# A change to a kernel

A Trainium2 kernel in raw Bass. Each change is traced through the code before it is run; then its result is given, and at the end why.

## The inputs

From the reference program:

~~~python
D_MODEL = 1024
BATCH = 1
SEQ = 512
DEPTH = 2
DEC_BATCH = 8
DEC_SEQ = 4
PAST_LEN = 1024
PAGE_SIZE = 128
M_HEADS = 4
M_HEAD_DIM = D_MODEL // 8
M_WIDTH = M_HEADS * M_HEAD_DIM
CONV_WIDTH = 4
M_CHUNK = 64
A_HEAD_DIM = 64
A_HEADS = (D_MODEL // 2) // A_HEAD_DIM
A_KV_HEADS = A_HEADS // 2
A_GROUP = A_HEADS // A_KV_HEADS
A_WIDTH = A_HEADS * A_HEAD_DIM
A_KV_WIDTH = A_KV_HEADS * A_HEAD_DIM
IDX_HEADS = 8
IDX_DIM = 64
TOPK_MAX = 256
Q_BLOCK = 128
ROPE_THETA = 10000.0
D_FF = ((8 * D_MODEL // 3 + 255) // 256) * 256
NORM_EPS = 1e-6
PROJ_SPLITS = (M_WIDTH, M_WIDTH, M_WIDTH, M_WIDTH, M_HEADS, M_HEADS,
               A_WIDTH, A_KV_WIDTH, A_KV_WIDTH, IDX_HEADS * IDX_DIM, IDX_DIM, IDX_HEADS)
D_IN = sum(PROJ_SPLITS)
MIX_WIDTH = M_WIDTH + A_WIDTH
kernel_name = "hybrid_mlstm_dsa_decoder_step"
_drawn_inputs = setup_inputs
def setup_inputs(seed: int = 0) -> dict:
    key = jax.random.key(seed)
    ks = jax.random.split(key, 24)
    n_pages = PAST_LEN // PAGE_SIZE
    n_used = DEC_BATCH * n_pages
    n_pool = n_used + n_used // 4
    def nrm(k, shape, scale=1.0):
        return scale * jax.random.normal(k, shape, jnp.float32)
    page_table = jax.random.permutation(ks[5], n_pool)[:n_used].reshape(DEC_BATCH, n_pages).astype(jnp.int32)
    b_gate = jnp.concatenate([nrm(ks[13], (DEPTH, M_HEADS), 0.1),
                              3.0 + nrm(ks[14], (DEPTH, M_HEADS), 0.5)], axis=-1)
    return {
        "x_prompt": nrm(ks[0], (BATCH, SEQ, D_MODEL)),
        "x_sample": nrm(ks[1], (DEC_BATCH, DEC_SEQ, D_MODEL)),
        "cache_k": nrm(ks[2], (DEPTH, n_pool, PAGE_SIZE, A_KV_HEADS, A_HEAD_DIM)),
        "cache_v": nrm(ks[3], (DEPTH, n_pool, PAGE_SIZE, A_KV_HEADS, A_HEAD_DIM)),
        "cache_kidx": nrm(ks[4], (DEPTH, n_pool, PAGE_SIZE, IDX_DIM)),
        "page_table": page_table,
        "state_C": nrm(ks[6], (DEPTH, DEC_BATCH, M_HEADS, M_HEAD_DIM, M_HEAD_DIM), 0.1),
        "state_n": nrm(ks[7], (DEPTH, DEC_BATCH, M_HEADS, M_HEAD_DIM), 0.1),
        "state_m": nrm(ks[8], (DEPTH, DEC_BATCH, M_HEADS)),
        "state_conv": nrm(ks[9], (DEPTH, DEC_BATCH, CONV_WIDTH - 1, 2 * M_WIDTH)),
        "g_mix": 1.0 + nrm(ks[10], (DEPTH, D_MODEL), 0.1),
        "w_in": nrm(ks[11], (DEPTH, D_MODEL, D_IN), D_MODEL ** -0.5),
        "conv_w": nrm(ks[12], (DEPTH, CONV_WIDTH, 2 * M_WIDTH), CONV_WIDTH ** -0.5),
        "b_gate": b_gate,
        "g_mout": 1.0 + nrm(ks[15], (DEPTH, M_WIDTH), 0.1),
        "g_q": 1.0 + nrm(ks[16], (DEPTH, A_HEAD_DIM), 0.1),
        "g_k": 1.0 + nrm(ks[17], (DEPTH, A_HEAD_DIM), 0.1),
        "w_out": nrm(ks[18], (DEPTH, MIX_WIDTH, D_MODEL), MIX_WIDTH ** -0.5),
        "g_ffn": 1.0 + nrm(ks[19], (DEPTH, D_MODEL), 0.1),
        "w_gate_up": nrm(ks[20], (DEPTH, D_MODEL, 2 * D_FF), D_MODEL ** -0.5),
        "w_down": nrm(ks[21], (DEPTH, D_FF, D_MODEL), D_FF ** -0.5),
    }
def setup_inputs(seed=0):
    import zlib
    import numpy as np
    out = dict(_drawn_inputs(seed))
    spreads = {}
    factors = {'g_q': 2.869}
    for name, (base, spread) in spreads.items():
        noise = np.random.default_rng([zlib.crc32(name.encode()), seed]).standard_normal(out[name].shape)
        drawn = base * np.exp(spread * noise) if base else spread * noise
        out[name] = __import__('jax').numpy.asarray(drawn.astype(out[name].dtype))
    for name, factor in factors.items():
        out[name] = (out[name] * factor).astype(out[name].dtype)
    return out
~~~

## The kernel

This version passes the check below. Parts that the changes do not touch are left out, as marked.

~~~python
from contextlib import ExitStack
import concourse.bass as bass
from concourse import mybir
F32 = mybir.dt.float32
F32R = mybir.dt.float32r
I32 = mybir.dt.int32
ACT = mybir.ActivationFunctionType
ALU = mybir.AluOpType
AX = mybir.AxisListType
P = 128
D = 1024
KT = D // P
SEQ = 512
DB, DT = 8, 4
NS = DB * DT
T = SEQ + NS
HALF = T // 2
DEPTH = 2
PAGE = 128
PAGES = 8
PAST = PAGE * PAGES
CONV_ROW = 568
POOL = DB * PAGES * 5 // 4
MH = 4
KVH, QH, IH, HD = 4, 8, 8, 64
DFF = 2816
FT = DFF // P
EPS = 1e-6
NEG = -1e30
# ... lines 30 to 36 stand in the diff
MQ, MK, MV, MO, MI, AQ, AK, IQ, IK = 0, 512, 1024, 1536, 2048, 2056, 2568, 3080, 3592
SLABS = ([("small", 0, 80)]
         + [("tok", c, 512) for c in (IQ, AQ, AK, MV, MO)]
         + [("conv", MQ, 512), ("conv", MK, 512)]
         + [("out", 0, 512), ("out", 512, 512)] + [("ffn", 256 * j, 256) for j in range(FT // 2)]
         + [("down", P * j, P) for j in range(KT)])
CONV0 = 1 + 5 * 5
OUT0 = CONV0 + 8
FFN0 = OUT0 + 8
DOWN0 = FFN0 + 2 * FT
SLOTS = {"small": 1, "tok": 5, "conv": 4, "out": 4, "ffn": 4, "down": 1}
CHUNK0 = 1
FEAT0 = CHUNK0 + 5 * KT
def slots_before(i):
    return sum(SLOTS[kind] for kind, _, _ in SLABS[:i])
STORES = 2 + DB + 1 + 2
CONST = [("ident", P), ("ones", P), ("cos", 160), ("sin", 160), ("bcm", NS), ("blk", DB), ("rep", 2 * P),
         ("sel", MH * P), ("newpen", NS), ("pen0", P)]
CAT = {}
NCONST = 0
for _name, _n in CONST:
    CAT[_name] = (NCONST, _n)
    NCONST += _n
def build(nc, A, O):
    ctx = ExitStack()
    with ctx:
        def sb(name, cols, rows=P, dt=F32):
            return ctx.enter_context(nc.sbuf_tensor(name, [rows, cols], dt))
        layer_semaphores = []
        def sem(name, layer=True):
# ... lines 67 to 89 left out
        s_out_done = sem("out_done")
# ... lines 91 to 110 left out
        s_kt_turned = sem("kt_turned")
# ... lines 112 to 166 left out
        s_kt_copied = sem("kt_copied")
# ... lines 168 to 170 left out
        s_s_ptc = sem("s_ptc")
# ... lines 172 to 207 left out
        s_s_turned = sem("s_turned")
# ... lines 209 to 212 left out
        s_a_turned = sem("a_turned")
        s_sample_mask = sem("sample_mask")
        s_s_logits = sem("s_logits")
# ... lines 216 to 218 left out
        s_dve_chain = sem("dve_chain")
# ... lines 220 to 239 left out
        pages = sb("pages", DB * PAGES, 1, I32)
        with ExitStack() as mixing:
            ring, proj, xn, cq, qk2, R4 = (mixing.enter_context(nc.sbuf_tensor(name, [P, cols], F32)) for name, cols in (
                ("ring", 2 * 4096),
                ("proj", 13860),
                ("xn", KT * T),
                ("cq", KT * T),
                ("qk2", KT * T),
                ("R4", 4224)))
        ring_low, h_high, x_high, x_low, w_split_even, w_split_odd = (ctx.enter_context(nc.sbuf_tensor(name, [P, cols], F32R)) for name, cols in (
            ("ring_low", 2 * 4096), ("h_high", 13860), ("x_high", KT * T), ("x_low", KT * T), ("w_split_even", KT * T), ("w_split_odd", 4096)))
        psum = ctx.enter_context(nc.psum_tensor("psum", [P, 8 * 512], F32))
        def ps(bank, n=1):
            return psum[:, 512 * bank:512 * (bank + n)]
        def const(name, rows=P):
            a, n = CAT[name]
            return con[0:rows, a:a + n]
        ident, ones = const("ident"), const("ones")
        xv = x[:, :].rearrange("p (k t) -> p k t", k=KT)
        xnv = xn[:, :].rearrange("p (k t) -> p k t", k=KT)
        sqv = cq[:, :].rearrange("p (k t) -> p k t", k=KT)
        x_spill = nc.dram_tensor("x_spill", (P, KT * T), F32).ap()
        def conv_place(m):
            return (x, 2048 + CONV_ROW * m) if m < MH else (qk2, 2048 + CONV_ROW * (m - MH))
        def conv_row(m):
            buf, at = conv_place(m)
            return buf[:, at:at + CONV_ROW]
        def conv_samples(m):
            buf, at = conv_place(m)
            return buf[:, at + 3 + SEQ:at + 571].rearrange("p (b c) -> p b c", b=DB)[:, :, 0:DT]
        g80 = proj[:, 0:400].rearrange("p (t c) -> p t c", t=5)
        qi = proj[:, 400:3600].rearrange("p (t h d) -> p t h d", t=5, h=10)
        qk = proj[:, 3600:7440].rearrange("p (t h d) -> p t h d", t=5, h=12)
        va = proj[:, 7440:8720].rearrange("p (t c) -> p t c", t=5)
        mv = proj[:, 8720:11300].rearrange("p (t h c) -> p t h c", t=5, h=MH)
        mo = proj[:, 11300:13860].rearrange("p (t c) -> p t c", t=5)
        hid = proj[:, 0:FT * T].rearrange("p (f t) -> p f t", f=FT)
        htok = proj[:, 400:2960].rearrange("p (t h d) -> p t h d", t=5, h=MH)
        kw = xn[:, 0:2560].rearrange("p (t h d) -> p t h d", t=5, h=MH)
# ... lines 279 to 285 stand in the diff
        gr = ([rawr[0:MH, T * r:T * r + T] for r in range(3)]
              + [proj[0:MH, 8720 + T * r:8720 + T * r + T] for r in range(4)])
        rm, ra = pen[0:MH, 0:T], pen[0:MH, T:2 * T]
        relu_p = R4[:, 0:1024].rearrange("p (s c) -> p s c", s=2)
        relu_s = R4[:, 0:2 * KEYS].rearrange("p (g c) -> p g c", g=2)
        ki_pages = R4[:, 2400:3424].rearrange("p (s g d) -> p s g d", s=2, g=PAGES)
        wx = R4[0:NS, 3500:3756]
        sd = [buf.rearrange("p (s t) -> p s t", s=4) for buf in (R4[:, 0:2048], ring[:, 4096:6144])]
        dtmp = R4[:, 2048:3072].rearrange("p (s t) -> p s t", s=2)
        ct = R4[:, 3072:4096].rearrange("p (s t) -> p s t", s=2)
        kmask = R4[0:NS, 3072:4096]
        wP = small[:, 0:32].rearrange("p (t h) -> p t h", t=4)
        wS = small[:, 32:96].rearrange("p (g c) -> p g c", g=2)
        qiTs = small[0:HD, 96:352].rearrange("p (b c) -> p b c", b=DB)
        kiTs = small[0:HD, 352:384]
        eps = small[:, 392:393]
        m8 = small[:, 384:392]
        mixv = xnv
        tail_rows = xn[0:27, 2560:3584]
        nrow = xn[0:DB, 3584:4096]
        c_end, n_end = R4[:, 3072:3584], R4[0:1, 3584:4096]
        sds = small[0:NS, 0:P].rearrange("p (h t) -> p h t", h=MH)
        cqs, dec_bc = small[:, P:2 * P], small[:, 256:288]
        den = small[:, 288:308].rearrange("p (t h) -> p t h", t=5)
        hss = small[:, 308:328].rearrange("p (t h) -> p t h", t=5)
        a_score = R4[:, 0:1536].rearrange("p (s c) -> p s c", s=3)
        a_pt = (R4[:, 1536:2048], kiT[:, :])
        a_neg = small[:, 328:336]
        a_sum = small[:, 336:352].rearrange("p (s h) -> p s h", s=2)
        s_stat = small[:, 352:357]
        s_rows = [proj[:, c:c + 256] for c in (12976, 13232)]
        s_q = kiT[:, :].rearrange("p (g b c) -> p g b c", g=2, b=DB)
        kTnew = small[:, 0:64].rearrange("p (g s) -> p g s", g=2)
        kTb = [proj[:, c:c + 2048].rearrange("p (g s) -> p g s", g=2) for c in (8720, 400)]
        s_prob = proj[:, 10768:11824]
        s_pt = [buf.rearrange("p (g c) -> p g c", g=9) for buf in (proj[:, 11824:12976], rawr[:, 0:1152])]
        s_value = (ps(7)[:, 0:256], ps(0)[:, 0:256])
        s_logit = (psum[:, 0:KEYS], psum[:, 3 * 512 - NS:3 * 512 - NS + KEYS])
        small_ss = rawr[:, 1024:1084].rearrange("p (t h) -> p t h", t=5)
        m0T = tiny[0:MH, 0:8]
        bgate = tiny[0:MH, 8:10]
        mrow = tiny[0:MH, 46:55]
        winter = tiny[0:MH, 10:42]
        decT = tiny[0:8, 42:46]
        acol = gcols[:, 0:60].rearrange("p (t q h) -> p t q h", t=5, q=3)
        def logit_parts(g, turned):
            c = NS * g
            return ((s_logit[g][:, c:c + 512], turned[:, :, 0:512]), (s_logit[g][:, c + 512:c + PAST], turned[:, :, 512:PAST]),
                    (s_logit[g][:, PAST * (1 - g):PAST * (1 - g) + NS], kTnew))
        def halves_of(buf):
# ... lines 336 to 342 stand in the diff
        def v_pages(b):
            return V_PLACE[b].rearrange("p (g c) -> p g c", g=PAGES)
        k_in = (s_kpage_in0, s_kpage_in1, s_kpage_in2, s_kpage_in3, s_kpage_in4, s_kpage_in5, s_kpage_in6, s_kpage_in7)
        v_in = (s_vpage_in0, s_vpage_in1, s_vpage_in2, s_vpage_in3, s_vpage_in4, s_vpage_in5, s_vpage_in6, s_vpage_in7)
        def sig(f):
            return rawr[:, T * (f % 2):T * (f % 2) + T].rearrange("p (h t) -> p h t", h=2)
        def w_part(f, part):
            w = (w_split_even if f % 2 == 0 else w_split_odd)[:, 2048 * part:2048 * part + 2048]
            return w.rearrange("p (k u c) -> p k u c", k=KT, u=2)
        xh = x_high[:, :].rearrange("p (k t) -> p k t", k=KT)
        xl = x_low[:, :].rearrange("p (k t) -> p k t", k=KT)
        rstd_ffn = pen[:, 0:T]
        hh = h_high[:, 0:FT * T].rearrange("p (f t) -> p f t", f=FT)
        def hid_low(f):
            buf, c = (x_high, T * f) if f < 8 else (x_low, T * (f - 8)) if f < 16 else (w_split_odd, T * (f - 16))
            return buf[:, c:c + T]
        def down_part(c, part):
            at = 512 * (c % 8) + 256 * part
            return w_split_even[:, at:at + 256]
        CHUNKS = FT // 2
        def slab_view(i):
            kind, _, n = SLABS[i]
            base = 4096 * (i % 2)
            nk = FT if kind == "down" else KT
            cols = 512 if kind == "ffn" else n
            return ring[:, base:base + nk * cols].rearrange("p (k n) -> p k n", k=nk)
# ... lines 369 to 375 left out
        def chunk_high(s, k):
            at = (11300 if s < 4 else 400) + 512 * (k % 4)
            return h_high[:, at:at + 512]
        def feature_high(m):
            at = 400 + 1024 * (m % 3)
            return h_high[:, at:at + 1024].rearrange("p (k n) -> p k n", k=KT)
# ... lines 382 to 386 left out
        def sync_layer(block, l):
            @block.sync
            def _(sp):
                w_in, w_out, w_gu, w_down = (A[n][bass.ds(l, 1), :, :] for n in ("w_in", "w_out", "w_gate_up", "w_down"))
                lay = bass.ds(l, 1)
                sp.dma_start(vec[0:32, :], A["conv_w"][lay, :, :].rearrange("a j (m p) -> (a j m) p", p=P)).then_inc(s_vec_in, 16)
                sp.dma_start(vec[32:40, :], A["g_mix"][lay, :].rearrange("a (k p) -> (a k) p", p=P)).then_inc(s_vec_in, 16)
                sp.dma_start(vec[40:48, :], A["g_ffn"][lay, :].rearrange("a (k p) -> (a k) p", p=P)).then_inc(s_vec_in, 16)
                sp.dma_start(vec[48:80, :], A["state_n"][lay, :, :, :].rearrange("a b h d -> (a b h) d")).then_inc(s_vec_in, 16)
                sp.dma_start(R4[0:24, 3072:4096], A["state_conv"][lay, :, :, :].rearrange("a b j c -> (a b j) c")).then_inc(s_vec_in, 16)
                def load_slab(i):
# ... lines 398 to 400 left out
                    if i >= 2:
                        sp.wait_ge(s_out_done, slots_before(i - 1))
# ... lines 403 to 411 left out
                def page(i):
                    return bass.ds(l * POOL + sp.value_load(pages[0:1, i:i + 1], min_val=0, max_val=POOL - 1), 1)
                def load_index_keys(b):
                    for g in range(PAGES):
                        src = A["cache_kidx"][page(b * PAGES + g), :, :].rearrange("a p d -> p (a d)")
# ... lines 417 to 419 left out
                sp.dma_start(pen[0:MH, 0:2 * T], A["gate_rows"][:, :]).then_inc(s_gate_in, 16)
                sp.dma_start(m0T, A["state_m"][lay, :, :].rearrange("a b h -> h (a b)"), allow_slow_non_contiguous=True).then_inc(s_gate_in, 16)
                sp.dma_start(bgate[:, 0:1], A["b_gate"][lay, 0:MH].rearrange("a h -> h a"), allow_slow_non_contiguous=True).then_inc(s_gate_in, 16)
                sp.dma_start(bgate[:, 1:2], A["b_gate"][lay, MH:2 * MH].rearrange("a h -> h a"), allow_slow_non_contiguous=True).then_inc(s_gate_in, 16)
                sp.dma_start(gqk[:, 0:HD], A["g_q"][lay, :].partition_broadcast(P).rearrange("p a n -> p (a n)")).then_inc(s_gate_in, 16)
                sp.dma_start(gqk[:, HD:2 * HD], A["g_k"][lay, :].partition_broadcast(P).rearrange("p a n -> p (a n)")).then_inc(s_gate_in, 16)
                sp.dma_start(gmout[:, :], A["g_mout"][lay, :].partition_broadcast(P).rearrange("p a n -> p (a n)")).then_inc(s_gate_in, 16)
                sp.wait_ge(s_conv_state_turned, 1)
                load_index_keys(0)
                load_index_keys(1)
                load_slab(2)
                load_slab(3)
                sp.wait_ge(s_rstd1, 1)
                sp.dma_start(x_spill, x[:, :]).then_inc(s_x_spilled, 16)
                sp.wait_ge(s_qi_roped, 1)
                sp.dma_start(O["kidx_p"][lay, 0, :, :].rearrange("a (t p) d -> p (a t) d", p=P), qi[:, 0:4, 8, :]).then_inc(s_kidx_stored, 16)
                sp.dma_start(O["kidx_s"][lay, :, :, :].rearrange("a b t d -> (a b t) d"), qi[0:NS, 4, 8, :]).then_inc(s_kidx_stored, 16)
                load_slab(4)
                load_slab(5)
                for b in range(2, DB):
                    sp.wait_ge(s_kiturn, 2 * b - 2)
                    load_index_keys(b)
                    if b == 4:
                        load_slab(6)
                load_slab(7)
                sp.wait_ge(s_out_free, 1 + 5 * 3)
                sp.dma_start(O["v_p"][lay, 0, :, :, :].rearrange("a (t p) h d -> p (a t) (h d)", p=P), va[:, 0:4, :]).then_inc(s_kv_stored, 16)
                sp.dma_start(O["v_s"][lay, :, :, :, :].rearrange("a b t h d -> (a b t) (h d)"), va[0:NS, 4, :]).then_inc(s_kv_stored, 16)
                sp.wait_ge(s_qk_ready, 1)
                sp.dma_start(O["k_p"][lay, 0, :, :, :].rearrange("a (t p) h d -> p (a t) (h d)", p=P), qk[:, 0:4, 8:12, :].rearrange("p t h d -> p t (h d)")).then_inc(s_kv_stored, 16)
                sp.dma_start(O["k_s"][lay, :, :, :, :].rearrange("a b t h d -> (a b t) (h d)"), qk[0:NS, 4, 8:12, :].rearrange("p h d -> p (h d)")).then_inc(s_kv_stored, 16)
# ... lines 451 to 474 stand in the diff
                sp.wait_ge(s_n_new, 1)
                sp.dma_start(O["n_s"][lay, :, :, :].rearrange("a b h d -> (a b) (h d)"), nrow).then_inc(s_stored, 16)
                sp.wait_ge(s_c_copied, 1)
                sp.dma_start(O["C_p"][lay, 0, :, :, :].rearrange("a h v d -> v (a h) d"), c_end.rearrange("p (h d) -> p h d", h=MH)).then_inc(s_stored, 16)
                sp.dma_start(O["n_p"][lay, 0, :, :].rearrange("a h d -> a (h d)"), n_end).then_inc(s_stored, 16)
# ... lines 480 to 502 stand in the diff
                load_slab(9)
                for i in range(10, len(SLABS)):
                    load_slab(i)
        def pool_layer(block, l):
            @block.gpsimd
            def _(pool):
                def cast_chunk(s, k):
                    if k == 0:
                        slab_arrived(pool, 1 + s)
                    if s == 4 and k == 0:
                        pool.wait_ge(s_idx_turned, 6)
                        pool.wait_ge(s_kidx_stored, 16 * 2)
                    if k >= 4:
                        pool.wait_ge(s_w_used, 7 * s + k - 3)
                    elif k == 3 and 1 <= s < 4:
                        pool.wait_ge(s_out_done, 1 + 5 * s)
                    elif 1 <= s < 4:
                        pool.wait_ge(s_w_used, 7 * (s - 1) + k + 5)
                    pool.tensor_copy(chunk_high(s, k), slab_view(1 + s)[:, k, :]).then_inc(s_w_high, 1)
                def cast_feature(m):
                    if m % 4 == 0:
                        slab_arrived(pool, 6 + m // 4)
                    if m == 0:
                        pool.wait_ge(s_w_used, 7 * 4 + 6)
                    elif m == 1:
                        pool.wait_ge(s_out_done, CONV0)
                    elif m >= 3:
                        pool.wait_ge(s_out_done, CONV0 + m - 2)
# ... lines 531 to 541 left out
                def copy_tails(m):
                    pool.wait_ge(s_out_free, CONV0 + m + 1)
# ... lines 544 to 564 left out
                for m in range(8):
                    low_feature(m)
                    if m == 2:
                        pool.wait_ge(s_out_free, CONV0)
# ... lines 569 to 584 left out
                for h in range(MH):
                    pool.tensor_tensor(c0[:, :, h, :], c0[:, :, h, :], dec_bc[:, DB * h:DB * h + DB].unsqueeze(2).broadcast_to([P, DB, P]), ALU.mult)\
# ... lines 587 to 596 left out
        def act_layer(block, l):
            @block.scalar
            def _(act):
# ... lines 600 to 604 left out
                def norm(squares, summed, rstd_ready, out):
                    for k in range(KT):
                        if squares is s_sq2:
                            act.wait_ge(s_out_free, OUT0 + k + 1)
# ... lines 609 to 613 left out
                def slot(n):
                    act.wait_ge(s_out_done, n + 1)
                    return ps(2 * (n % 2), 2)
                def token_tile(s, t, parts, func=ACT.Copy):
                    r = TILES[t][1]
                    act.wait_ge(s_out_done, 1 + 5 * s + t + 1)
# ... lines 620 to 630 left out
                def conv_silu(m):
                    act.wait_ge(s_conv_z, m + 1)
                    row, new = conv_row(m), conv_samples(m)
                    act.activation(row[:, 0:SEQ], row[:, 0:SEQ], ACT.Silu)
                    act.activation(row[:, SEQ:T].rearrange("p (b t) -> p b t", b=DB), new, ACT.Silu).then_inc(s_conv_silu, 1)
                def read_conv(m):
                    src = slot(CONV0 + m).rearrange("p (h t) -> p h t", h=2)
# ... lines 638 to 767 left out
                def head_squares(h, rows, tiles):
                    if rows == P and h >= 2:
                        act.wait_ge(s_head_squared, h - 1)
                    for t in tiles:
                        at = P * (4 * (h % 2) + t if rows == P else 8 + h)
                        ins = act.activation(rawr[0:rows, at:at + P], htok[0:rows, t, h, :], ACT.Square, accum_out=hss[0:rows, t, h:h + 1])
# ... lines 774 to 776 left out
                    d = dtmp[:, n % 2, P * (n % 4):SEQ]
                    act.activation(d, d, ACT.Exp).then_inc(s_dexp, 1)
                    if n % 4 == 3 and n >= 7:
                        act.wait_ge(s_num_read, n // 4)
                        head_squares(n // 4 - 1, P, range(4))
                act.wait_ge(s_num_read, MH)
                head_squares(MH - 1, P, range(4))
                act.wait_ge(s_num_read, MH + 1)
                for h in range(MH):
                    head_squares(h, NS, (4,))
                act.wait_ge(s_head_squared, 2 * MH)
                parts = [hss[0:rows, t, :] for rows, t in ((P, slice(0, 4)), (NS, slice(4, 5)))]
                for part in parts:
                    ins = act.activation(part, part, ACT.Ln, bias=eps[0:part.shape[0], :], scale=1.0 / P)
                step(ins)
                for part in parts:
                    ins = act.activation(part, part, ACT.Exp, scale=-0.5)
                ins.then_inc(s_hrstd, 1)
                act.wait_ge(s_c_sum, 1)
                act.activation(c_end, ps(2), ACT.Copy)
                act.activation(n_end, ps(3)[0:1, :], ACT.Copy).then_inc(s_c_copied, 1)
                act.wait_ge(s_c_new, MH)
                act.wait_ge(s_stored, 16 * STORES)
# ... lines 800 to 805 stand in the diff
                        if b >= 2 and i == 0:
                            act.wait_ge(s_s_log, b - 1)
                        act.activation(kTb[b % 2][:, i // 2, 512 * (i % 2):512 * (i % 2) + 512], ps(5 + i % 2), ACT.Copy).then_inc(s_kt_copied, 1)
                def sample_probs(g):
                    act.wait_ge(s_s_neg, g + 1)
                    act.activation(s_prob, s_logit[g], ACT.Exp, bias=s_stat[:, g:g + 1], scale=HD ** -0.5,
                                   accum_out=s_stat[:, 2 + g:3 + g]).then_inc(s_s_exp, 1)
# ... lines 813 to 823 stand in the diff
                    act.wait_ge(s_out_done, FFN0 + 2 * f + 1)
                    if f >= 2:
                        act.wait_ge(s_up_free, f - 1)
                    act.activation(sig(f), ps(0, 2).rearrange("p (h t) -> p h t", h=2)[:, :, 0:HALF], ACT.Silu).then_inc(s_gate_silu, 1)
                act.wait_ge(s_up_free, FT)
                for f in range(FT):
                    act.activation(hid_low(f), hid[:, f, :], ACT.Copy).then_inc(s_high_copied, 1)
                act.wait_ge(s_low_ready, FT)
                act.wait_ge(s_out_done, DOWN0 + 1)
                for f in range(FT):
                    act.activation(hh[:, f, :], hid[:, f, :], ACT.Copy).then_inc(s_hid_split, 1)
        def tensor_layer(block, l):
            @block.tensor
            def _(pe):
                def slot(n):
                    if n > FFN0 + 1 and n < DOWN0:
                        pe.wait_ge(s_up_free if n % 2 else s_gate_silu, (n - FFN0) // 2)
                    elif n >= DOWN0:
                        pe.wait_ge(s_out_free, n - 1 - 2 * FT)
                    elif n >= 2:
                        pe.wait_ge(s_out_free, n - 1)
                    return ps(2 * (n % 2), 2)
                def token_chunk(s, k, tiles=range(5)):
                    high, low = chunk_high(s, k), slab_low(1 + s)[:, k, :]
                    pe.wait_ge(s_w_low, chunk_unit(s, k) + 1)
                    for t in tiles:
# ... lines 850 to 856 left out
                        if k == KT - 1:
                            mm.then_inc(s_out_done, 1)
                        elif t == 4:
                            mm.then_inc(s_w_used, 1)
                def conv_tile(m, between=None):
                    n = CONV0 + m
# ... lines 863 to 866 left out
                    for k in range(KT):
# ... lines 868 to 871 left out
                        if k == KT - 1:
                            mm.then_inc(s_out_done, 1)
                        if between is not None:
                            between(k)
                def feature_tile(i, n, c, src):
# ... lines 877 to 884 left out
                    mm.then_inc(s_out_done, 1)
                def down_tile(m):
                    out = slot(DOWN0 + m)
                    for k in range(FT):
# ... lines 889 to 898 left out
                        if k == FT - 1:
                            mm.then_inc(s_out_done, 1)
                        elif k % 2 == 1:
                            mm.then_inc(s_down_used, 1)
                def split_tile(f, u):
# ... lines 904 to 915 left out
                    mm.then_inc(s_out_done, 1)
# ... lines 917 to 939 left out
                mm.then_inc(s_out_done, 1)
# ... lines 941 to 955 left out
                for t, (c, r) in enumerate(TILES):
                    for q, row in enumerate((0, 4, 5)):
                        pe.transpose(ps(7)[0:r, 12 * t + MH * q:12 * t + MH * q + MH], gr[row][:, c:c + r], ident[0:MH, 0:MH])
# ... lines 959 to 997 left out
                def turn_index_keys(b, hf):
                    if hf == 0:
                        pe.wait_ge(s_kipage_in0 if b % 2 == 0 else s_kipage_in1, 16 * PAGES * (b // 2 + 1))
# ... lines 1001 to 1033 left out
                def turn_pair(g):
                    if g == 0:
                        pe.wait_ge(s_out_free, CONV0)
# ... lines 1037 to 1084 left out
                pe.wait_ge(s_out_free, OUT0)
# ... lines 1086 to 1102 left out
                for g in range(9):
                    if g < 8:
# ... lines 1105 to 1107 left out
                        for i in range(4):
                            mm = pe.transpose(ps(g % 2)[:, P * i:P * i + P], c0[:, b0 + i, h, :], ident)
# ... lines 1110 to 1185 left out
                    pe.transpose(ps(6)[:, NS * i:NS * i + NS], qk[0:NS, 4, 2 * i:2 * i + 2, :].rearrange("p h d -> p (h d)"), ident[0:NS, 0:NS])
                for p in range(2):
                    mm = pe.transpose(ps(7)[:, NS * p:NS * p + NS], qk[0:NS, 4, 8 + 2 * p:10 + 2 * p, :].rearrange("p h d -> p (h d)"), ident[0:NS, 0:NS])
                mm.then_inc(s_s_turned, 1)
                def turn_out(j):
                    if j >= 2:
                        pe.wait_ge(s_a_copied, j - 1)
                    for f in range(4):
                        mm = pe.transpose(ps(4 + j % 2)[:, P * f:P * f + P], qk[:, j, 2 * f:2 * f + 2, :].rearrange("p h d -> p (h d)"), ident)
                    mm.then_inc(s_a_turned, 1)
                turn_out(0)
                turn_out(1)
                pe.wait_ge(s_c_copied, 1)
                for h in range(MH):
                    pe.wait_ge(s_hn_ready, h + 1)
                    if h >= 2:
                        pe.wait_ge(s_mix_copied, h - 1)
                    for t, (c, r) in enumerate(TILES):
                        mm = pe.transpose(ps(2 * (h % 2), 2)[:, c:c + r], htok[0:r, t, h, :], ident[0:r, 0:r])
                    mm.then_inc(s_mix_turned, 1)
                turn_out(2)
                turn_out(3)
                pe.wait_ge(s_mix_copied, MH)
# ... lines 1209 to 1216 stand in the diff
                        for q in range(4):
                            pg = 4 * (i % 2) + q
                            mm = pe.transpose(ps(5 + i % 2)[:, P * q:P * q + P], k_pages(b)[:, pg, P * (i // 2):P * (i // 2) + P], ident)
                        mm.then_inc(s_kt_turned, 1)
                def sample_logits(b):
                    pe.wait_ge(s_kt_copied, 4 * b + 4)
                    g, r0 = b // 4, NS * (b % 4)
                    for dst, keys in logit_parts(g, kTb[b % 2])[0:2]:
                        for p in range(2):
                            mm = pe.matmul(dst[r0:r0 + NS, :], s_q[:, p, b, :], keys[:, p, :], start=(p == 0), stop=False,
                                           skip_group_check=True)
                    mm.then_inc(s_s_log, 1)
                def finish_logits(g):
                    new = logit_parts(g, kTb[0])[2][0]
                    for b in range(4 * g, 4 * g + 4):
                        for p in range(2):
                            pe.matmul(new[NS * (b % 4):NS * (b % 4) + NS, :], s_q[:, p, b, :], kTnew[:, p, :], start=(p == 0), stop=False,
                                      skip_group_check=True)
                    pe.wait_ge(s_sample_mask, 1)
                    for (dst, _), (c, w) in zip(logit_parts(g, kTb[0]), ((0, 512), (512, 512), (PAST, NS))):
                        mm = pe.matmul(dst, const("rep", NS)[:, P * g:P * g + P], pen_s[:, c:c + w], start=False, stop=True,
                                       skip_group_check=True)
# ... lines 1239 to 1245 stand in the diff
                    pe.transpose(ps(2)[0:NS, P:2 * P], s_prob[:, new:new + NS], ident).then_inc(s_s_pt, 1)
                def sample_values(b):
                    g, r0 = b // 4, NS * (b % 4)
                    pe.wait_ge(s_s_ptc, g + 1)
                    pe.wait_ge(v_in[b], 16 * PAGES)
                    out = s_value[g][r0:r0 + NS, :]
                    for pg in range(PAGES):
                        pe.matmul(out, s_pt[g][:, pg, r0:r0 + NS], v_pages(b)[:, pg, :], start=(pg == 0), stop=False)
# ... lines 1254 to 1270 stand in the diff
                        turn_probs(1)
                    sample_values(b)
                for g in range(2):
                    pe.wait_ge(s_s_rows_ready, g + 1)
                    for p in range(2):
                        mm = pe.transpose(ps(1)[:, P * (2 * g + p):P * (2 * g + p) + P], s_rows[g][:, P * p:P * p + P], ident)
                mm.then_inc(s_s_rows_turned, 1)
                pe.wait_ge(s_mix_ready, 1)
                for m in range(8):
                    feature_tile(8 + m // 4, OUT0 + m, P * (m % 4), mixv)
                    if m >= 2:
                        sum_squares(s_sq2, m - 2)
                sum_squares(s_sq2, KT - 2)
                sum_squares(s_sq2, KT - 1).then_inc(s_sum2, 1)
                for f in range(FT):
                    split_tile(f, 0)
                    split_tile(f, 1)
                pe.wait_ge(s_up_free, FT)
                feature_tile(10 + FT // 2, DOWN0, 0, hid)
                for m in range(1, KT):
                    down_tile(m)
        def vector_layer(block, l):
            @block.vector
            def _(dve):
# ... lines 1295 to 1299 left out
                def spread(ap, shape, at):
                    return ap.unsqueeze(at).broadcast_to(shape)
# ... lines 1302 to 1323 left out
                def rope(buf, h0, nh, tmp):
                    for tiles, r in ((slice(0, 4), P), (slice(4, 5), NS)):
                        nt = 4 if r == P else 1
                        a = buf[0:r, tiles, h0:h0 + nh, 0:32]
                        b = buf[0:r, tiles, h0:h0 + nh, 32:64]
# ... lines 1329 to 1354 left out
                def seqs(row):
                    return row[:, SEQ:T].rearrange("p (b t) -> p b t", b=DB)
# ... lines 1357 to 1432 left out
                def taps(m, js):
                    row, r_ = conv_row(m), raw[m]
                    if js[0] == 0:
                        dve.wait_ge(s_out_free, CONV0 + m + 1)
                    for j in js:
                        w = vT[:, 8 * j + m:8 * j + m + 1]
                        if j == 0:
                            ins = dve.tensor_scalar(row, r_[:, j:j + CONV_ROW], w, None, ALU.mult)
                        else:
                            ins = dve.scalar_tensor_tensor(out=row, in0=r_[:, j:j + CONV_ROW], scalar=w, in1=row, op0=ALU.mult, op1=ALU.add)
# ... lines 1443 to 1480 left out
                for t, (_, r) in enumerate(TILES):
                    dve.wait_ge(s_ktok_turned, t + 1)
                    if t == 0:
                        dve.wait_ge(s_out_done, OUT0)
                    dve.tensor_tensor(kw[0:r, t, :, :], ps(2 + t % 2)[0:r, :].rearrange("p (h d) -> p h d", h=MH),
                                      columns(t, r, 2).unsqueeze(2).broadcast_to([r, MH, P]), ALU.mult).then_inc(s_ktok_copied, 1)
                for _ in range(PICKS_TURN):
# ... lines 1488 to 1517 left out
                def add_memories(h):
                    dve.wait_ge(s_c_decayed, h + 1)
                    dve.wait_ge(s_u_sum, h + 1)
                    dve.tensor_tensor(c0[:, :, h, :], c0[:, :, h, :], ps(6, 2).rearrange("p (b d) -> p b d", b=DB), ALU.add).then_inc(s_c_new, 1)
# ... lines 1522 to 1538 left out
                for n in range(4 * MH):
# ... lines 1540 to 1548 left out
                    if n in PICKS_MEM:
# ... lines 1550 to 1563 left out
                dve.wait_ge(s_s_turned, 1)
# ... lines 1565 to 1580 left out
                for j in range(4):
                    dve.wait_ge(s_a_turned, j + 1)
                    dve.tensor_copy(mixv[:, 4:8, P * j:P * j + P], ps(4 + j % 2).rearrange("p (f t) -> p f t", f=4)).then_inc(s_a_copied, 1)
                for _ in range(TOPK_S // 8 - PICKS_CONV - PICKS_TURN - len(PICKS_MEM)):
# ... lines 1585 to 1601 left out
                def halves(n):
                    dve.wait_ge(s_out_done, n + 1)
# ... lines 1604 to 1615 left out
                for m in range(KT):
                    v = xv[:, m, :].rearrange("p (h t) -> p h t", h=2)
                    dve.tensor_tensor(v, v, halves(OUT0 + m), ALU.add).then_inc(s_out_free, 1)
                split_weights(0)
                dve.wait_ge(s_out_free, OUT0 + KT)
# ... lines 1621 to 1631 left out
                def split_down(c):
# ... lines 1633 to 1635 left out
                    if c >= 8:
                        m, k = (c - 8) // CHUNKS, (c - 8) % CHUNKS
                        if k == CHUNKS - 1:
                            dve.wait_ge(s_out_done, DOWN0 + m + 2)
# ... lines 1640 to 1658 left out
        with nc.Block() as block:
            @block.sync
            def _(sp):
                sp.dma_start(con[:, :], A["consts"][:, :]).then_inc(s_x_in, 16)
                sp.dma_start(xtok[:, 0:4, :], A["x_prompt"][0, :, :].rearrange("(t p) d -> p t d", p=P)).then_inc(s_x_in, 16)
                sp.dma_start(xtok[0:NS, 4, :], A["x_sample"][:, :, :].rearrange("b t d -> (b t) d")).then_inc(s_x_in, 16)
                sp.dma_start(pages[:, :], A["page_table"][:, :].rearrange("(a b) g -> a (b g)", a=1)).then_inc(s_x_in, 16)
# ... lines 1666 to 1719 left out
_INS = ["x_prompt", "x_sample", "cache_k", "cache_v", "cache_kidx", "page_table", "state_C", "state_n", "state_m", "state_conv",
        "g_mix", "w_in", "conv_w", "b_gate", "g_mout", "g_q", "g_k", "w_out", "g_ffn", "w_gate_up", "w_down"]
def _constants():
# ... lines 1723 to 1736 left out
    row = np.arange(NS)
    same = row[:, None] // DT == row[None, :] // DT
    put("bcm", (same & (row[:, None] <= row[None, :])).astype(np.float32))
    put("newpen", np.where(same & (row[None, :] <= row[:, None]), 0.0, NEG))
    put("blk", (row[:, None] // DT == np.arange(DB)[None, :]).astype(np.float32))
    wide = np.arange(2 * P)
    put("rep", ((wide[None, :] // NS == row[:, None] // DT) & (wide[None, :] % DT == row[:, None] % DT)).astype(np.float32))
# ... lines 1744 to 1750 left out
def kernel(**inputs):
# ... lines 1752 to 1756 left out
    for n in ("cache_k", "cache_v"):
        data[n] = data[n].reshape(DEPTH * POOL, PAGE, KVH * HD)
    data["cache_kidx"] = data["cache_kidx"].reshape(DEPTH * POOL, PAGE, HD)
    data["consts"], data["gate_rows"] = _constants()
    arrays, A, O = {}, {}, {}
    for n, a in data.items():
        arrays[f"in_{n}_dram"] = a
        A[n] = nc.dram_tensor(f"in_{n}_dram", a.shape, mybir.dt.from_np(a.dtype), kind="ExternalInput").ap()
    for n, shape in _OUTS:
        O[n] = nc.dram_tensor(f"out_{n}_dram", shape, F32, kind="ExternalOutput").ap()
    build(nc, A, O)
    r = run_bass_kernel_spmd(nc, [arrays], core_ids=[0])
    return tuple(r.results[0][f"out_{n}_dram"] for n, _ in _OUTS)
~~~

## The check

Each version is built for the chip and then run in the instruction-level simulator with its race detector on. The run must end, and the outputs must be finite and agree with the reference within bounds. A version can fail by a data race, a semaphore race, a deadlock, NaN or inf, wrong values, a read of memory that it has not written, or a refusal by the build. The simulator fills memory that was never written with NaN and refuses most reads of bytes that still belong to an earlier tile. The race detector takes semaphore waits and drains, with what follows from them, as order. Queue order serves between TensorE's matmuls and transposes, except in the row-tile case below; on another engine it does not order a compute instruction's write after an earlier compute instruction's read, whatever the distance. It also counts as data races, when nothing orders them, two engines on one PSUM bank and 32-partition quadrant, reads included; two matmuls from different row tiles of one tiling mode into one bank and quadrant; and two Pool instructions in which different Q7 cores both read or both write the same 16 partitions, the cores being counted from each operand's start partition. A wait on an engine's compute instruction covers its earlier compute instructions. Most reads of SBUF or PSUM bytes last written under another tensor's name are refused, padding included.

## Change 1, to the kernel above

~~~diff
--- before.py
+++ after.py
@@ -30,7 +30,7 @@
 GONE = -3e38
 KEYS = PAST + NS
 TOPK_P, TOPK_S = 128, 256
-PICKS_CONV, PICKS_TURN, PICKS_MEM = 12, 6, range(1, 16, 2)
+PICKS_CONV, PICKS_TURN, PICKS_MEM = 12, 2, range(3, 16, 4)
 AP_STEPS = 6
 AP_LAG = 3
 TILES = [(0, P), (P, P), (2 * P, P), (3 * P, P), (SEQ, NS)]
@@ -279,7 +279,7 @@
         raw = [rawr[:, 576 * (m % 3):576 * (m % 3) + 576] for m in range(8)]
         qiT = qk2[:, 0:2048].rearrange("p (g t) -> p g t", g=4)
         kiTb = qk2[0:HD, 2048:4096].rearrange("p (s c) -> p s c", s=2)
-        c0 = cq[:, 0:4096].rearrange("p (b h d) -> p b h d", b=DB, h=MH)
+        c0 = ring[:, 0:4096].rearrange("p (b h d) -> p b h d", b=DB, h=MH)
         qT = qk2[:, 0:2048].rearrange("p (g t) -> p g t", g=4)
         kT2 = x[:, 0:1024].rearrange("p (g t) -> p g t", g=2)
         penv = pen[:, :].rearrange("p (j s) -> p j s", j=3)
@@ -336,7 +336,7 @@
             return [buf[:, c:c + 2048] for c in (0, 2048)]
         (first0, first1), (cq0, cq1), (qk0, qk1) = (halves_of(buf) for buf in (ring[:, 0:4096], cq, qk2))
         spare0, spare1 = proj[:, 5392:7440], proj[:, 3344:5392]
-        K_PLACE = (first0, first1, cq0, cq1, spare0, qk0, cq0, first0)
+        K_PLACE = (cq0, cq1, first0, first1, spare0, qk0, cq0, first0)
         V_PLACE = halves_of(ring[:, 4096:8192]) + halves_of(R4) + [spare1, qk1, cq1, spare0]
         def k_pages(b):
             return K_PLACE[b].rearrange("p (g c) -> p g c", g=PAGES)
@@ -451,24 +451,22 @@
                 sp.wait_ge(s_gate_rows_ready, 1)
                 sp.dma_start(O["m_p"][lay, 0, :].rearrange("a h -> h a"), mrow[:, 0:1], allow_slow_non_contiguous=True).then_inc(s_kv_stored, 16)
                 sp.dma_start(O["m_s"][lay, :, :].rearrange("a b h -> h (a b)"), mrow[:, 1:9], allow_slow_non_contiguous=True).then_inc(s_kv_stored, 16)
-                sp.wait_ge(s_out_done, OUT0)
+                sp.wait_ge(s_out_done, CONV0 + 4)
                 for b in range(DB):
                     sp.dma_start(c0[:, b, :, :], A["state_C"][lay, b, :, :, :].rearrange("a h v d -> v (a h) d")).then_inc(s_c0_in, 16)
+                sp.wait_ge(s_out_done, OUT0)
                 sp.dma_start(nrow, A["state_n"][lay, :, :, :].rearrange("a b h d -> (a b) (h d)")).then_inc(s_c0_in, 16)
-                def load_pages(b, names):
+                def load_keys(b):
                     for g in range(PAGES):
-                        at = page(b * PAGES + g)
-                        for name in names:
-                            buf, sem = (k_pages(b), k_in[b]) if name == "cache_k" else (v_pages(b), v_in[b])
-                            sp.dma_start(buf[:, g, :], A[name][at, :, :].rearrange("a p d -> p (a d)")).then_inc(sem, 16)
-                def load_both(b):
-                    load_pages(b, ("cache_k", "cache_v"))
+                        sp.dma_start(k_pages(b)[:, g, :], A["cache_k"][page(b * PAGES + g), :, :].rearrange("a p d -> p (a d)")).then_inc(k_in[b], 16)
+                load_keys(0)
+                load_keys(1)
+                for g in range(PAGES):
+                    sp.dma_start(v_pages(1)[:, g, :], A["cache_v"][page(PAGES + g), :, :].rearrange("a p d -> p (a d)")).then_inc(v_in[1], 16)
+                load_keys(5)
                 sp.wait_ge(s_tail_copied, 1)
                 sp.dma_start(O["conv_p"][lay, 0, :, :].rearrange("a j c -> (a j) c"), tail_rows[0:3, :]).then_inc(s_stored, 16)
                 sp.dma_start(O["conv_s"][lay, :, :, :].rearrange("a b j c -> (a b j) c"), tail_rows[3:27, :]).then_inc(s_stored, 16)
-                load_pages(0, ("cache_k",))
-                load_pages(1, ("cache_k", "cache_v"))
-                load_pages(5, ("cache_k",))
                 sp.wait_ge(s_c_new, MH)
                 for b in range(DB):
                     sp.dma_start(O["C_s"][lay, b, :, :, :].rearrange("a h v d -> v (a h) d"), c0[:, b, :, :]).then_inc(s_stored, 16)
@@ -480,23 +478,16 @@
                 sp.wait_ge(s_stored, 16 * STORES)
                 sp.wait_ge(s_kv_stored, 16 * 6)
                 sp.wait_ge(s_kidx_stored, 16 * 2)
-                load_pages(2, ("cache_k",))
-                load_pages(3, ("cache_k",))
+                load_keys(2)
+                load_keys(3)
                 sp.wait_ge(s_a_turned, 4)
-                load_pages(4, ("cache_k",))
-                load_pages(0, ("cache_v",))
-                load_pages(2, ("cache_v",))
-                load_pages(3, ("cache_v",))
-                load_pages(4, ("cache_v",))
-                load_pages(5, ("cache_v",))
+                load_keys(4)
                 sp.wait_ge(s_kt_turned, 4)
-                load_pages(7, ("cache_k",))
-                sp.wait_ge(s_kt_turned, 4 * 4)
-                load_both(6)
+                load_keys(6)
+                sp.wait_ge(s_kt_turned, 4 * 3)
+                load_keys(7)
                 sp.wait_ge(s_x_spilled, 16)
                 sp.dma_start(x[:, :], x_spill).then_inc(s_x_back, 16)
-                sp.wait_ge(s_kt_turned, 4 * 5)
-                load_pages(7, ("cache_v",))
                 sp.wait_ge(s_kt_turned, 4 * DB)
                 load_slab(8)
                 sp.wait_ge(s_s_pv, 2)
@@ -800,6 +791,10 @@
                 for h in range(MH):
                     act.wait_ge(s_mix_turned, h + 1)
                     act.activation(mixv[:, h, :], ps(2 * (h % 2), 2)[:, 0:T], ACT.Copy).then_inc(s_mix_copied, 1)
+                def load_values(b):
+                    for g in range(PAGES):
+                        row = act.value_load(pages[0:1, b * PAGES + g:b * PAGES + g + 1], min_val=0, max_val=POOL - 1)
+                        act.dma_start(v_pages(b)[:, g, :], A["cache_v"][bass.ds(l * POOL + row, 1), :, :].rearrange("a p d -> p (a d)")).then_inc(v_in[b], 16)
                 def copy_keys(b):
                     for i in range(4):
                         act.wait_ge(s_kt_turned, 4 * b + i + 1)
@@ -813,11 +808,24 @@
                     act.wait_ge(s_s_pt, g + 1)
                     act.activation(s_pt[g][:, 0:8, :].rearrange("p g c -> p (g c)"), ps(5, 2), ACT.Copy)
                     act.activation(s_pt[g][0:NS, 8, :], ps(2)[0:NS, P:2 * P], ACT.Copy).then_inc(s_s_ptc, 1)
-                for b in range(6):
-                    copy_keys(b)
-                sample_probs(0)
+                load_values(0)
+                load_values(5)
+                copy_keys(0)
+                load_values(2)
+                copy_keys(1)
+                load_values(3)
+                copy_keys(2)
+                act.wait_ge(s_a_turned, 4)
+                act.wait_ge(s_s_turned, 1)
+                load_values(4)
+                copy_keys(3)
+                load_values(6)
+                copy_keys(4)
+                copy_keys(5)
+                load_values(7)
                 copy_keys(6)
                 copy_keys(7)
+                sample_probs(0)
                 sample_probs(1)
                 norm(s_sq2, s_sum2, s_rstd2, rstd_ffn.rearrange("p (h t) -> p h t", h=2))
                 for f in range(FT):
@@ -1209,8 +1217,6 @@
                 pe.wait_ge(s_s_q_ready, 1)
                 def turn_keys(b):
                     pe.wait_ge(k_in[b], 16 * PAGES)
-                    if b == 6:
-                        pe.wait_ge(s_s_ptc, 1)
                     for i in range(4):
                         if 4 * b + i >= 2:
                             pe.wait_ge(s_kt_copied, 4 * b + i - 1)
@@ -1239,7 +1245,7 @@
                     mm.then_inc(s_s_logits, 1)
                 def turn_probs(g):
                     pe.wait_ge(s_s_exp, g + 1)
-                    pe.wait_ge(s_kt_copied, 24 if g == 0 else 32)
+                    pe.wait_ge(s_kt_copied, 4 * DB)
                     for i in range(8):
                         pe.transpose(ps(5, 2)[:, P * i:P * i + P], s_prob[:, NS * g + P * i:NS * g + P * i + P], ident)
                     new = PAST * (1 - g)
@@ -1254,17 +1260,15 @@
                     pe.matmul(out, s_pt[g][0:NS, 8, r0:r0 + NS], va[0:NS, 4, :], start=False, stop=True).then_inc(s_s_pv, 1)
                 pe.wait_ge(s_a_copied, 4)
                 turn_keys(0)
-                for b in range(5):
-                    turn_keys(b + 1)
+                for b in range(DB):
+                    if b + 1 < DB:
+                        turn_keys(b + 1)
+                    if b == DB - 1:
+                        turn_probs(0)
                     sample_logits(b)
-                    if b == 3:
+                    if b == 5:
                         finish_logits(0)
-                turn_probs(0)
-                sample_logits(5)
-                turn_keys(6)
-                turn_keys(7)
-                sample_logits(6)
-                sample_logits(7)
+                pe.wait_ge(s_s_ptc, 1)
                 finish_logits(1)
                 for b in range(DB):
                     if b == 4:
~~~

### Trace

1. The diff in order.
 - PICKS_TURN goes 6→2 and PICKS_MEM goes range(1,16,2) (8 entries)→range(3,16,4) (4 entries).
 - c0 moves from cq to ring[:, 0:4096].
 - K_PLACE becomes (cq0, cq1, first0, first1, spare0, qk0, cq0, first0).
 - SP queue: the c0 loads wait for s_out_done ≥ CONV0+4, nrow still for OUT0. Key loads 0, 1, 5 and value load 1 move before the s_tail_copied wait. Later loads are re-gated, and most V loads leave SP.
 - ACT queue: load_values issues V DMAs for 0,2,3,4,5,6,7. sample_probs(0) moves after copy_keys(7).
 - PE queue: turn_keys(6) loses its s_s_ptc wait, turn_probs waits for s_kt_copied ≥ 32, the loop is reordered, finish_logits(0) moves to b==5, and a s_s_ptc wait precedes finish_logits(1).

2. Picks. The remainder is TOPK_S//8 − 12 − 2 − 4 = 32 − 18 = 14 (before: 32 − 12 − 6 − 8 = 6). The total stays 32. The semaphore steps of picks are in lines left out; each pick is the same helper, so only placement moves.

3. c0 in ring[:, 0:4096]. Slab i sits at 4096*(i%2), so this half holds even slabs. SLABS: 0 small, 1–5 tok, 6 and 7 conv, 8 and 9 out. The half's last tenant is slab 6 (conv MQ), features m=0..3. CONV0 = 26. Does s_out_done ≥ CONV0+4 cover every reader of slab 6? Feature m increments at its k = KT−1, so count 30 means conv tiles 0..3 are done. The casts and low parts (Pool) that read slab 6 feed those tiles, so PE waited on them. The wait agrees with the constant. load_slab(8) itself comes after s_kt_turned ≥ 32.

4. Slab 8 versus c0 and keys. Stores of C_s read c0 and are covered by s_stored ≥ 16*STORES before load_keys(2) into first0. STORES = 2+8+1+2 = 13, which is conv_p, conv_s, eight C_s, n_s, C_p and n_p. That closes first0 and first1 for keys 2 and 3. Other readers of c0 are PE transposes, finished before s_c_new through the DVE adds in place: the u sums come after them on PE's queue. The decayed write on Pool precedes add_memories by s_c_decayed. Closed.

5. Early keys 0 and 1 go into cq0 and cq1. After the out_done ≥ OUT0 (34) wait, who still uses cq? It held c0 before from that same point, loaded after OUT0, so cq's earlier tenants were free for a DMA write then. The sqv and low feature users are finished by OUT0 as before. Does any newer user of cq arise? cq is named in sqv, V_PLACE cq1 (b=6) and K_PLACE 0, 1, 6 only. The norm before FFN writes sqv: squares for s_sq2 wait s_out_free ≥ OUT0+k+1, which follows the value matmuls. Closed.

6. Key 5 goes to qk0 = qk2[:, 0:2048], V1 to V_PLACE[1] = ring[:, 6144:8192]. Both formerly loaded after s_tail_copied, now before it. qk2[:, 0:2048] is qT; qT is used for attention logits of the prompt and conv features. Previously load 5 followed s_out_done OUT0, the c0 load, nrow and s_tail_copied. What does s_tail_copied give? conv_place for m≥4 uses qk2 from 2048 upward, ending at 2048+568*4 = 4320 > 4096 = qk2's width? KT*T = 8*544 = 4352, so it fits. The tails are read from raw rows by copy_tails, waiting s_out_free CONV0+m+1; they are written to tail_rows = xn[0:27, 2560:3584]. The last tail, m=7, needs s_out_free ≥ 34, evacuation of conv tile 7. So s_tail_copied added: all conv tiles evacuated. qk0 is columns 0:2048, not written by conv rows. qT's readers are prompt attention matmuls, whose second use is defined in lines left out. qiT shares these columns; index scores finish before the picks.

7. Are qT reads finished at OUT0 in out_done? SP already passed s_qk_ready, s_gate_rows_ready and OUT0, and the prompt attention runs on PE in or around the conv tiles (`conv_tile(m, between)`). PE order: `turn_pair(g)` waits s_out_free CONV0 and the attention exps live in R4; sd also lives in R4[:, 0:2048] and ring[:, 4096:6144], used after the conv phase. a_pt uses R4[:, 1536:2048], which sd[0] overlaps, so attention ends before sd starts. s_out_done ≥ 34 is raised by the last conv tile; attention steps run within conv tiles, between their k steps, by `between(k)`. Whether any attention step trails conv tile 7 lies in lines left out.

8. V1 at ring[:, 6144:8192]: the odd half's tenant is slab 7 (features 4..7), fully read by OUT0 = 34 on the same argument as slots_before(8). sd[1] uses 4096:6144, disjoint. Closed by s_out_done OUT0.

9. ACT value loads. V0 at ring[:, 4096:6144] overlaps sd[1]. load_values(0) follows on ACT the s_mix_turned MH waits, `act.wait_ge(s_stored, 16 * STORES)` and s_c_new. sd[1] readers are PE number matmuls of the heads; the mix transposes follow the head normalisation, hence s_num_read. Closed. V5 at qk1 = qk2[:, 2048:4096]: conv rows m≥4 live there, feeding k for mLSTM, done by then.

10. V2 = R4[:, 0:2048], V3 = R4[:, 2048:4096]. sd[0], dtmp, ct and c_end sit there. c_end and n_end (R4 up to 4096) are stored under s_stored, waited. kmask = R4[0:NS, 3072:4096] and wx at 3500:3756 overlap V3! The sample picks end on DVE late: 14 trailing picks after the s_a_turned copies. relu_s = R4[:, 0:2112] overlaps V2 and V3 too, and kmask overlaps ct (3072:4096) and c_end. What do picks touch? The picks work on a score buffer; pen_s is a separate name, and s_sample_mask marks the mask. Previously SP loaded V2 and V3 after s_stored, kv_stored, kidx_stored and a_turned 4.

11. Is that a_turned 4 wait needed for R4? V2 and V3 now issue before `act.wait_ge(s_a_turned, 4)`. turn_out transposes qk (proj 3600:7440), not R4. So a_turned matters for spare0 (5392:7440) and spare1 (3344:5392) only. For R4, relevant earlier users are sd/dtmp/ct, finished by c_sum and the head reads. V4 at spare1 follows s_a_turned 4 and s_s_turned 1, and qi at 400:3600 overlaps 3344:3600, kidx store being older: qi tiles end with t=4, stored on SP under s_kidx_stored, not awaited on ACT. But pool's cast_chunk(4) already waits `s_kidx_stored, 16 * 2` early, and ACT's later work descends from it. k_p and k_s stores read qk on the SP queue under s_kv_stored.

12. Does ACT's load_values(4) follow the k_p store? ACT has waited for a_turned, s_turned and s_stored ≥ 208, never s_kv_stored. Heads 8:12 of tile t sit at 3600+768t+512..+768: tile 0 is 4112:4368, tile 1 4880:5136, inside spare1. The k_p store is a DMA on SP, issued before C_s; its completion is signalled by s_kv_stored. The Trainium skill's DMA page states that nothing orders DMAs across engines or even on one queue other than the completion semaphore. ACT is however gated transitively: copy_keys(2) precedes load_values(4) and waits s_kt_turned ≥ 12; turn_keys(2) waits k_in[2] ≥ 128; load_keys(2) was issued after SP waited s_kv_stored ≥ 96. The chain closes.

13. V6 = cq1 after copy_keys(3): key 1 was read by turn_keys(1), s_kt_turned ≥ 8, met at 16. V7 = spare0 after copy_keys(5), s_kt_turned ≥ 24: key 4 read by count 20. Key 6 into cq0 at s_kt_turned 4: key 0 read. Key 7 into first0 at 12: key 2 read. All close. spare0 for key 4 needs a_turned 4, present.

14. PSUM and kTb. turn_keys use banks 5/6; s_logit[0] is columns 0:1056 (banks 0–2), s_logit[1] starts 1504, ending 2560: new part at column 1504:1536 (bank 2), main in banks 3, 4. sample_logits(4) and (5) write banks 3, 4 before finish_logits(0): disjoint. finish_logits(1) writes bank 2 columns 480:512 with start=True while ACT may read s_logit[0] in bank 2; the new s_s_ptc 1 wait covers that read. turn_probs(0) transposes into bank 2 columns 128:256 after s_s_exp 1. Group 0's new-key start clears bits only in its own written quadrants of bank 2.

15. Loop deadlock test at b=7: turn_probs(0) runs before sample_logits(7). It waits s_s_exp ≥ 1 and s_kt_copied ≥ 32. ACT copies 32 units: copy_keys(7) has the wait s_s_log ≥ b−1 = 6, met by sample_logits(5). turn_keys(7) ran at b=6 before sample_logits(6). Then sample_probs(0) waits s_s_neg 1, from finish_logits(0) at b=5. sample_probs then waits s_s_pt 1 from turn_probs(0): met. s_s_log in copy_keys(6) needs 5: sample_logits(4) runs after turn_keys(5); fine. ACT load_values(4) waits a_turned, no cycle. SP loads key 7 at 12, no cycle.

16. kTb[0] = proj 8720:10768, kTb[1] = proj 400:2448; s_prob 10768 and s_pt 11824 are disjoint. s_value[1] is bank 0, first written after turn_probs(1). Closed.

17. Sample masks: finish_logits(0) waits s_sample_mask on PE after b=5 logits. DVE's path to s_sample_mask needs picks and s_a_turned, both independent of later PE work. The riskiest access is V4 over the k_p source, closed by k_in[2] after s_kv_stored. The residual risk is early key 5 over qT and V3 near kmask, both in lines left out. The forecast is a pass.

Verdict before the run: it passes the check (chance of passing: 66 in 100).

### Result

The version passed the check. It also gave the right result on a Trainium2 chip.

## Why change 1 passed

A near version failed with a data race:

~~~text
PsumBankConflict: PSUM bank conflict (core 0): PE WRITE(psum) and the earlier DVE READ(psum) both use PSUM bank 2, partitions 0-31, and nothing orders them: the earlier instruction is DVE instruction #577 and engine PE is only synchronized with DVE instructions through #576.
Prior Instruction I-11928 : DVE TensorReduce wait:S[s_logits]>=1 out=[dt.float32@small_set+356:[[400, 128], [1, 1]]] in=[dt.float32@psum_set:[[4096, 128], [1, 1056]]] op=AluOpType.max axis=AxisListType.X  update:S[dve_chain]++1
[cut]
~~~

From that version to this one:

~~~diff
--- before.py
+++ after.py
@@ -1264,9 +1264,11 @@
                     if b + 1 < DB:
                         turn_keys(b + 1)
+                    if b == DB - 1:
+                        turn_probs(0)
                     sample_logits(b)
                     if b == 5:
                         finish_logits(0)
+                pe.wait_ge(s_s_ptc, 1)
                 finish_logits(1)
-                turn_probs(0)
                 for b in range(DB):
                     if b == 4:
~~~

The easiest place to break is PSUM bank 2. `s_logit[0]` is columns 0:1056, so its last 32 columns (1024:1056) lie in bank 2. The new-key part of `s_logit[1]` is columns 1504:1536, also bank 2, and `finish_logits(1)` writes it. Different columns do not help: the check and the Trainium skill's PSUM page both forbid two engines on one bank and quadrant at once.

The near version ran `finish_logits(1)` straight after the loop, with `turn_probs(0)` behind it. Its message names DVE #577, a max over 1056 columns that waits for s_logits>=1: the group 0 maximum. PE was synchronized with DVE only through #576. The PE write is likely the first new-key matmul of `finish_logits(1)`, for b = 4, on partitions 0-31; the message does not name it.

Here `turn_probs(0)` comes first. Its `pe.wait_ge(s_s_exp, g + 1)` follows `sample_probs(0)`, which waits `s_s_neg`, likely raised after that maximum (the DVE lines are left out). Then `pe.wait_ge(s_s_ptc, 1)` also covers ACT's copy from `ps(2)[0:NS, P:2 * P]`, bank 2 again. The kernel before the change had the same order: `turn_probs(0)` ran early, and `turn_keys(6)` waited `s_s_ptc`.

The trace in hindsight. The forecast was right. Step 14 decided it: it placed the write in bank 2, columns 480:512, and named the `s_s_ptc` wait and `s_s_exp`. It named only ACT as reader and missed the DVE maximum that the near version's message shows; the same waits cover it. Step 15 showed that moving `turn_probs(0)` to b = 7 makes no cycle.



Steps 6, 7 and 10 rested on left-out lines. The result settles their doubts for this version: early key 5 over `qT` and V3 near `kmask` raised no race. Step 17 named the V4 load as the riskiest access; the message points to bank 2 instead.

To carry over. When PE work on one group's logits is reordered around another group's softmax, list the PSUM banks the two groups share and check that every reader of the first group, the DVE maximum as well as the ACT exponent and copy, is behind a wait PE passes before the next write.
